# A change to a kernel

A Trainium2 kernel in raw Bass. Each change is traced through the code before it is run; then its result is given, and at the end why.

## The inputs

From the reference program:

~~~python
D_MODEL = 1024
BATCH = 1
SEQ = 256
DEPTH = 1
CHUNK = 64
POOL_GROUPS = 4
POOL_WINDOWS = (2, 4, 8, 16)
POOL_WIDTH = D_MODEL // 2
POOL_GROUP_DIM = POOL_WIDTH // POOL_GROUPS
SB_HEAD_DIM = 64
SB_HEADS = D_MODEL // 128
SB_WIDTH = SB_HEADS * SB_HEAD_DIM
SB_BLOCK = 128
MEM_LEN = 256
X_HEADS = 4
X_HEAD_DIM = D_MODEL // 16
X_WIDTH = X_HEADS * X_HEAD_DIM
N_BRANCHES = 3
D_FF = -(-8 * D_MODEL // (3 * 256)) * 256
RMS_EPS = 1e-6
IN_WIDTH = POOL_WIDTH + 3 * SB_WIDTH + X_WIDTH + N_BRANCHES * D_MODEL
HEAD_DIM = 64
MOBA_HEADS = 8
MOBA_BLOCK = 256
MOBA_TOPK = 3
DSA_HEADS = 8
DSA_MAX_TOPK = 256
IDX_HEADS = 8
IDX_DIM = 64
N_GROUPS = 4
EXPERTS_PER_GROUP = 8
N_EXPERTS = N_GROUPS * EXPERTS_PER_GROUP
EXPERT_TOPK = 2
EXPERT_FF = 512
DISPATCH_BLOCK = 256
Q_CHUNK = 128
ROPE_THETA = 10000.0
NEG = -1e30
MOBA_WIDTH = MOBA_HEADS * HEAD_DIM
DSA_WIDTH = DSA_HEADS * HEAD_DIM
IDX_SCALE = (IDX_HEADS * IDX_DIM) ** -0.5
IN_COLS = sum(IN_SIZES)
def setup_inputs(seed=0):
    out = dict(first_inputs(seed))
    for name, value in second_inputs(seed + 1).items():
        if name != "x":
            out[name + "_2"] = value
    return out
def setup_inputs(seed=0):
    import zlib
    import numpy as np
    out = dict(_drawn_inputs(seed))
    spreads = {}
    factors = {'pool_scale': 2.792,
     'norm_mem': 6.942,
     'norm_ffn_post': 3.063,
     'g_mix_2': 4.26,
     'g_ffn_2': 4.033,
     'b_group_2': 8.0,
     'b_expert_2': 16.01,
     'g_final_2': 8.093}
    for name, (base, spread) in spreads.items():
        noise = np.random.default_rng([zlib.crc32(name.encode()), seed]).standard_normal(out[name].shape)
        drawn = base * np.exp(spread * noise) if base else spread * noise
        out[name] = __import__('jax').numpy.asarray(drawn.astype(out[name].dtype))
    for name, factor in factors.items():
        out[name] = (out[name] * factor).astype(out[name].dtype)
    return out
~~~

## The kernel

This version passes the check below. Parts that the changes do not touch are left out, as marked.

~~~python
import numpy as np
import concourse.bass as bass
from concourse import mybir
F32 = mybir.dt.float32
F32R = mybir.dt.float32r
I32 = mybir.dt.int32
ACT = mybir.ActivationFunctionType
ALU = mybir.AluOpType
AX = mybir.AxisListType
P = 128
T = 256
TB = T // P
D = 1024
KC = D // P
DH = 64
HEADS = 8
X_HEADS = 4
FF = 2816
UNIT = 2048
UC = 256
# ... lines 21 to 26 stand in the diff
EFF = 512
SLOTS = 32
QUAD = 4
WINDOWS = (2, 4, 8, 16)
# ... lines 31 to 37 stand in the diff
TABLE_W = _at
def make_table():
    t = np.zeros((P, TABLE_W), np.float32)
    def put(name, value):
        a, b = TABLE[name]
        t[:, a:b] = value
    i, j = np.arange(P)[:, None], np.arange(P)[None, :]
    put("ident", i == j)
    put("later", i > j)
    put("before", i < j)
# ... lines 48 to 53 left out
    put("rotate", rot)
    put("keep", np.concatenate([i < j, np.ones((P, P)), i < j], 1))
    put("hide", np.where(np.concatenate([j <= i, np.ones((P, P), bool), j <= i], 1), 0.0, NEG))
# ... lines 57 to 59 left out
    put("sin", np.tile(np.sin(ang), (1, 2)))
    put("slot", np.arange(SLOTS)[None, :])
    put("rev", EXPERTS - np.arange(EXPERTS)[None, :])
    put("revg", GROUPS - np.arange(GROUPS)[None, :])
# ... lines 64 to 76 left out
def unit_plan(a):
    units = []
    def add(name, w, c0, kc=KC, cols=UC, k0=0, **more):
        src = w[k0 * P:(k0 + kc) * P, c0:c0 + cols].rearrange("(c p) n -> p c n", p=P)
# ... lines 81 to 97 left out
    def add_down(i):
        src = down[i * UC:(i + 1) * UC, :].rearrange("(c p) n -> p c n", p=P)
# ... lines 100 to 107 left out
    src = w2.rearrange("(c p) n -> p c n", p=P)
    units.append(dict(name="kiwi", kc=KC, cols=136, form="K",
                      src=[(0, DH, src[:, :, 3584:3584 + DH]), (DH, 136, src[:, :, 3584:3656])]))
# ... lines 111 to 125 left out
def step_plan(units):
# ... lines 127 to 181 left out
    assert not waiting
# ... lines 183 to 209 left out
def layers_kernel(nc, a, table, windows, out):
# ... lines 211 to 216 left out
    at = base
    def put(name, shape, dt):
        nonlocal at
        t = nc.alloc_sbuf_tensor_at(name, shape, dt, offset=at)
        at += -(-4 * int(np.prod(shape[1:])) // 32) * 32
        return t
    SLOT_B = 4 * UNIT
    arena_at = at
    arena = put("arena", [P, 12, UNIT], F32)
    ring = arena[:, 1:4, :]
    split_at = at
    w_hi = put("w_hi", [P, 3, UNIT], F32R)
    w_lo = put("w_lo", [P, 3, UNIT], F32R)
    split_end = at
    x_at = at
    x_hi = put("x_hi", [P, KC, T], F32R)
    x_lo = put("x_lo", [P, KC, T], F32R)
    o_at = at
    o_hi = put("o_hi", [P, 10, T], F32R)
    o_lo = put("o_lo", [P, 10, T], F32R)
# ... lines 237 to 242 stand in the diff
    stat = put("stat", [P, 8, 8], F32)
    sq_part = put("sq_part", [P, TB, 4], F32)
    minus_half = put("minus_half", [P, TB], F32)
    w_route = put("w_route", [P, KC, 36], F32)
    b_route = put("b_route", [P, 36], F32)
    softmax = put("softmax", [P, 16], F32)
    index_w = put("index_w", [P, TB, 8], F32)
    best8 = put("best8", [P, TB, 8], F32)
    passes_i = put("passes_i", [P, 1], I32)
    assert at <= nc.sbuf_usable_end, (at, nc.sbuf_usable_end)
    def const(name):
        lo, hi = TABLE[name]
        return tab[:, lo:hi]
    ident = const("ident")
# ... lines 257 to 259 left out
    def temp(name, shape, dt=F32, at_=None):
        nonlocal where
        if at_ is None:
            at_ = where
            where += 4 * int(np.prod(shape[1:]))
            assert where <= temp_end, name
        return nc.alloc_sbuf_tensor_at(name, shape, dt, offset=at_)
# ... lines 267 to 278 left out
    win = temp("win", [P, 4, CAUSAL], at_=arena_at)
    pool_w_sb = temp("pool_w_sb", [P, 4, P])
    mixed = temp("mixed", [P, 4, T], at_=gates_at + 16384 + 1024)
    x_f = temp("x_f", [P, KC, T], at_=gates_at)
    rstd_row = temp("rstd_row", [P, T], at_=arena_at + 6144)
    junk = temp("junk", [P, D], at_=temp_at)
    mem_tok = temp("mem_tok", [P, TB, D], at_=gates_at + 8192)
    rows = temp("rows", [36, P], at_=gates_at + 16384 + 5120)
    y_tok = temp("y_tok", [P, TB, D], at_=gates_at + 8192)
# ... lines 288 to 290 left out
    kb, qb = (temp(n, [P, 4, T]) for n in ("kb", "qb"))
    vb = temp("vb", [P, TB, 512])
    ki = temp("ki", [P, T])
    score = temp("score", [P, CAUSAL])
    work = temp("work", [P, CAUSAL])
    qi, ka, qa = (temp(n, [P, 4, T]) for n in ("qi", "ka", "qa"))
    va = temp("va", [P, TB, 512])
    assert where == arena_at + 10 * SLOT_B
    gates2 = temp("gates2", [P, 16, T])
# ... lines 300 to 305 stand in the diff
        nonlocal mo
        size = -(-4 * int(np.prod(shape[1:])) // 32) * 32
        if where is None:
            where = mo
            mo += size
        assert mo <= split_end, name
        return nc.alloc_sbuf_tensor_at(name, shape, dt, offset=where)
    assert o_end - o_at >= 16384 + 4096
    y_quad = moe("y_quad", [P, D], where=o_at + 16384)
# ... lines 315 to 323 stand in the diff
    gate_e = moe("gate_e", [P, TB, EXPERTS])
    rank = moe("rank", [P, TB, EXPERTS])
    slot_no = moe("slot_no", [P, SLOTS])
    one_hot = moe("one_hot", [P, TB, P])
    gated_hot = moe("gated_hot", [P, TB, P])
    gate_T = moe("gate_T", [P, T])
    xg = moe("xg", [P, KC, P])
    silu_e = moe("silu_e", [P, P])
    hid = moe("hid", [P, P])
    hid_T = moe("hid_T", [P, P])
    ps = nc.alloc_psum_tensor("ps", [P, 8, 512], F32)
# ... lines 335 to 339 left out
        bank = {"g": 0, "u": 1}.get(x["name"], turn % 2)
# ... lines 341 to 347 left out
    even_w, odd_w = ([slots(s, b) for s, b in zip(at3, (KC, KC, 4))] for at3 in SLOT_OF)
    third_w = [t[:, :, :].rearrange("p s (c n) -> p (s c) n", c=b // 2) for t, b in zip(third, (KC, KC, 4))]
    def sem(name):
        return nc.alloc_semaphore(name)
    landed = [sem(f"unit_landed{i}") for i in range(3)]
    hi_ready, lo_ready = sem("w_hi_ready"), sem("w_lo_ready")
    unit_done = sem("unit_done")
    out_act, out_dve = sem("unit_out_act"), sem("unit_out_dve")
    in_mem, in_rows, in_ident, in_table, in_win, in_mix = (
        sem(f"in_{n}") for n in ("mem", "rows", "ident", "table", "windows", "mix"))
    in_x = [sem("in_x0"), sem("in_x1")]
    in_gain = [sem("in_gain0"), sem("in_gain1")]
    h_ready, sq_ready, y_half, sq_half = sem("h_ready"), sem("sq_part_ready"), sem("ffn_y_half"), sem("ffn_sq_half")
    row_done, f_ready, xh_ready, x_ready = sem("rstd_row_done"), sem("x_f_ready"), sem("x_hi_ready"), sem("x_ready")
    half_ready, sig_ready = sem("minus_half_ready"), sem("gate_sigmoid")
    row_kept, gate2_scaled = sem("row_kept"), sem("gate2_scaled")
    gate_out, up_out = sem("ffn_gate_out"), sem("ffn_up_out")
    sum_ready, sum_hi, n3_ready = sem("merge_sum_ready"), sem("merge_hi"), sem("n3_ready")
    hg_ready, route_T, route_out = sem("hg_ready"), sem("route_T"), sem("route_out")
    vec_T = sem("vec_T")
    sq_done, mean_done, root_done, norm_T = (sem(n) for n in ("sq_done", "mean_done", "rstd_done", "norm_T"))
    pool_w, pool_mixed, pool_p, pool_out = (sem(n) for n in ("pool_w", "pool_mixed", "pool_p", "pool_out"))
    z_done, prep_done, exp_done, mid_ready, mid_done, expo_ready, a_done, right_ready, o_done, pair_out = (
        sem(n) for n in ("z_done", "prep_done", "exp_done", "mid_ready", "mid_done", "expo_ready", "a_done",
                         "right_ready", "o_done", "pair_out"))
    merged_ready = sem("merged_ready")
    act_hi, act_ready = sem("ffn_act_hi"), sem("ffn_act_ready")
# ... lines 375 to 381 stand in the diff
    in_third3 = [sem(f"third_w{n}_in") for n in (1, 3, 2)]
    route_in, route_exp = sem("route_in"), sem("route_exp")
    xg_part, hot_part, slot_moved = sem("xg_part"), sem("hot_part"), sem("slot_moved")
    hot_ready, xg_done, xg_ready, gt_done, gt_ready = (sem(n) for n in ("hot_ready", "xg_done", "xg_ready",
                                                                        "gt_done", "gt_ready"))
    e_w1 = sem("e_w1")
    e_up, e_silu, e_hid, e_T, e_hidT, e_y, e_yA, e_yD = (sem(n) for n in (
        "e_up", "e_silu", "e_hid", "e_T", "e_hidT", "e_y", "e_y_act", "e_y_dve"))
    comb_done, comb_added = sem("comb_done"), [sem("comb_added0"), sem("comb_added1")]
    fin_ready, fin_out = sem("final_ready"), sem("final_out")
    def landings(u):
        return 16 * sum(len(units[v]["src"]) for v in range(u % 3, u + 1, 3))
# ... lines 394 to 416 left out
    norm_event, post_event, moe_event, last_event = (0, 1, 3, 5), (2, 4), 6, 7
# ... lines 418 to 427 left out
    def _(sp):
        def load(u):
# ... lines 430 to 432 left out
            dst = ring[:, u % 3, 0:kc * cols].rearrange("p (c n) -> p c n", c=kc)
            for c0, c1, src in units[u]["src"]:
                sp.dma_start(dst[:, :, c0:c1], src).then_inc(landed[u % 3], 16)
        for tb in range(TB):
# ... lines 437 to 445 left out
        with sp.Fori(2, NF - 1) as i:
            addresses = [sp.snap(i * UC), sp.snap(i * UC + FF), sp.snap(i * 2 - 2)]
            freed = [sp.snap(i * 3 + (S2 - 3 + j - 2)) for j in range(3)]
            for j in range(3):
                s = (S2 + j) % 3
                sp.wait_ge(lo_ready, freed[j])
                if j < 2:
                    dst = ring[:, s, :].rearrange("p (c n) -> p c n", c=KC)
                    src = up_v[:, :, bass.ds(addresses[j], UC)]
                else:
                    dst = ring[:, s, :].rearrange("p (c n) -> p c n", c=2)
                    src = down_v[:, bass.ds(addresses[j], 2), :]
                sp.dma_start(dst, src).then_inc(landed[s], 16)
# ... lines 459 to 461 left out
        def expert_load(e, places, which, landing):
            src = sources[which][:, bass.ds(e, 1), :, :].rearrange("p e c n -> p (e c) n")
            sp.dma_start(places[which], src).then_inc(landing, 16)
# ... lines 465 to 500 left out
        for tb in range(TB):
            sp.wait_ge(fin_ready, tb + 1)
            sp.dma_start(out[0, P * tb:P * tb + P, :], n3[:, tb, :]).then_inc(fin_out, 16)
        sp.wait_ge(fin_out, 32)
    @block.gpsimd
    def _(pool):
# ... lines 507 to 520 left out
        def add_up(layer):
            g, n, u0 = ((gates, 8, first["merge"]), (gates2, 8, second_merge))[layer]
            for j in range(4):
                for b in (1, 2)[:2 - layer]:
                    u = u0 + (4 + 2 * j + b - 1 if layer == 0 else 4 + j)
                    total = g[:, 2 * j:2 * j + 2, :].rearrange("p a b -> p (a b)")
# ... lines 527 to 529 left out
                    nc.gpsimd.tensor_tensor(total, total, part, ALU.add).then_inc(sum_ready, 1)
# ... lines 531 to 533 left out
        for c0, n, w, b in ((0, GROUPS, "w_group_2", "b_group_2"), (GROUPS, EXPERTS, "w_expert_2", "b_expert_2")):
            pool.dma_start(w_route[:, :, c0:c0 + n], a[w][0].rearrange("(c p) n -> p c n", p=P))\
                .then_inc(in_route, 16)
            pool.dma_start(b_route[:, c0:c0 + n], a[b][0].partition_broadcast(P)).then_inc(in_route, 16)
# ... lines 538 to 555 left out
    def _(pe):
        mm = nc.tensor.matmul
# ... lines 558 to 579 left out
        def dense(x, bank, hi, lo, part_ready=None):
# ... lines 581 to 636 left out
        def row(n):
            pe.wait_ge(root_done, norm_event[n] + 1)
            for tb in range(TB):
                scale = stat[:, norm_event[n], 6 + tb:7 + tb].to_broadcast([P, P])
# ... lines 641 to 648 left out
        def norm(n):
# ... lines 650 to 658 left out
            if n == 0:
                pe.wait_ge(in_rows, 80)
                nc.tensor.transpose(ps[:, 7, 0:36], rows[:, :], ident[0:36, 0:36]).then_inc(vec_T, 1)
# ... lines 662 to 678 left out
        def middle(k, lo):
# ... lines 680 to 682 left out
            m, src = ps[:, (6, 2)[k % 2], :], prob_b[k % 2]
            if kind(k) == "sb":
                later = const("later")
# ... lines 686 to 712 left out
        def route_logits(r):
            pe.wait_ge(route_out, r + 1)
            if r == 0:
                pe.wait_ge(in_route, 64)
# ... lines 717 to 722 left out
        for step, *arg in plan:
# ... lines 724 to 744 left out
            elif step == "pool_window":
# ... lines 746 to 748 left out
                for g in range(4):
                    dst = ps[:, 6, T * g:T * g + T] if g < 2 else ps[:, 7, T * (g - 2):T * (g - 2) + T]
# ... lines 751 to 754 left out
            elif step == "pool_mix":
                pe.wait_ge(pool_mixed, 1)
                pe.wait_ge(in_mix, 16)
                for g in range(4):
                    dst = ps[:, 6, T * g:T * g + T] if g < 2 else ps[:, 7, T * (g - 2):T * (g - 2) + T]
# ... lines 760 to 785 left out
            elif step == "rope":
# ... lines 787 to 791 left out
                mm(ps[:, 7, 0:n], const("rotate"), prob_b[r % 2][:, 0:n], start=True, stop=True)\
                    .then_inc(rot_done, 1)
            elif step == "index":
                pe.wait_ge(rope_done, 3)
                for i in (arg[0], arg[0] + 1):
# ... lines 797 to 800 left out
                    mm(ps[:, bank, 0:P], q[:, 0:P], kk[:, 0:P], start=True, stop=True)
                    mm(ps[:, bank, P:CAUSAL], q[:, P:T], kk, start=True, stop=True).then_inc(ix_z, 1)
            elif step == "route":
# ... lines 804 to 807 left out
                for tb in range(TB):
                    for c in range(2):
                        last = nc.tensor.transpose(ps[:, 2 + r, T * c + P * tb:T * c + P * tb + P],
                                                   n3[:, tb, UC * r + P * c:UC * r + P * c + P], ident)
                last.then_inc(route_T, 1)
            elif step == "memory":
                if arg[0] == 0:
                    row(1)
            elif step in ("finish", "topk", "select", "sigmoid"):
                pass
# ... lines 818 to 830 stand in the diff
            if not looped:
                pe.wait_ge(n3_ready, 2)
# ... lines 833 to 839 stand in the diff
            for tb in range(TB):
                last = nc.tensor.transpose(ps[:, 0, P * tb:P * tb + P], gated_hot[:, tb, :], ident)
            last.then_inc(gt_done, 1)
            pe.wait_ge(xg_part, q + 1)
            pe.wait_ge(xg_ready, q + 1)
            for e in range(QUAD):
                if looped:
                    places, landing = (even_w, odd_w)[e % 2], landed_w[e % 2]
# ... lines 848 to 852 left out
                done = pe.snap(e0 + e) if looped else e
                for n in range(2):
                    pe.wait_ge(landing[n], arrived)
                    for c in range(KC):
                        for g in range(4):
                            last = mm(ps[SLOTS * g:SLOTS * g + SLOTS, 4 + e % 2, P * n:P * n + P],
                                      xg[:, c, SLOTS * e:SLOTS * e + SLOTS], places[n][:, c, P * g:P * g + P],
                                      start=c == 0, stop=c == KC - 1, tile_position=(0, SLOTS * g))
                    last.then_inc((e_w1, e_up)[n], 1)
                pe.wait_ge(e_hid, done + 1)
                nc.tensor.transpose(ps[:, 6, 0:P], hid[:, :], ident).then_inc(e_T, 1)
# ... lines 864 to 885 left out
    def _(act):
        chain = [0]
        fn = nc.scalar.activation
        def link(ins):
            chain[0] += 1
            ins.then_inc(act_chain, 1)
            act.wait_ge(act_chain, chain[0])
        nc.scalar.add_instruction(mybir.InstLoadActFuncSet(act_func_set_id=EXP_AND_LN, ins=[], outs=[],
                                                           name=nc.get_next_instruction_name()))
        act.dma_start(ident, table[:, 0:P]).then_inc(in_ident, 16)
# ... lines 896 to 906 left out
        def split_one(u):
# ... lines 908 to 912 left out
            fn(w_hi[:, u % 3, 0:n], ring[:, u % 3, 0:n], ACT.Copy).then_inc(hi_ready, 1)
        def split_ffn(i, j):
# ... lines 915 to 920 left out
            fn(w_hi[:, s, :], ring[:, s, :], ACT.Copy).then_inc(hi_ready, 1)
        copies = {"mk": mk, "q": q1, "k": k1, "xq": xq}
        tokens = {"mv": mv, "p": p_tok, "v": v1, "vb": vb, "va": va}
        def evacuate(u):
# ... lines 925 to 928 left out
            if name in copies:
                scale = 0.125 if name in ("q", "xq") else 1.0
                dst = copies[name][:, 2 * j:2 * j + 2, :].rearrange("p a b -> p (a b)")
                fn(dst, full, ACT.Copy, scale=scale).then_inc(out_act, 1)
            elif name in tokens:
                dst = tokens[name]
# ... lines 935 to 937 left out
                else:
                    for tb in range(TB):
                        ins = fn(dst[:, tb, UC * j:UC * j + UC], full[:, UC * tb:UC * tb + UC], ACT.Copy,
                                 scale=stat[:, norm_event[3], 6 + tb:7 + tb])
                        link(ins) if tb == 0 else ins.then_inc(out_act, 1)
            elif name in ("gate", "gate2"):
                dst = (gates if name == "gate" else gates2)[:, 2 * j:2 * j + 2, :]
                fn(dst.rearrange("p a b -> p (a b)"), full, ACT.Copy).then_inc(out_act, 1)
            elif name == "kiwi":
                act.wait_ge(sq_done, 4)
                link(fn(score_b[0][0:8, 0:T], full[0:8, T:2 * T], ACT.Copy, scale=512.0 ** -0.5))
                fn(prob_b[0][:, 0:T], full[:, 0:T], ACT.Copy).then_inc(out_act, 1)
            elif name in ROPED:
# ... lines 951 to 953 left out
                fn(prob_b[r % 2][:, :], full, ACT.Copy).then_inc(out_act, 1)
            else:
                raise ValueError(name)
        def squares(event, src, ready, junk=junk):
# ... lines 958 to 961 left out
        def norm_hi(n, g):
            act.wait_ge(f_ready, 4 * n + g + 1)
            fn((x_hi, o_hi)[n][:, 2 * g:2 * g + 2, :].rearrange("p a b -> p (a b)"),
               x_f[:, 2 * g:2 * g + 2, :].rearrange("p a b -> p (a b)"), ACT.Copy).then_inc(xh_ready, 1)
        def column_squares(src, j, count, junk=junk):
# ... lines 967 to 970 left out
        def scores(k):
            s = k % 2
            if kind(k) == "sb":
# ... lines 974 to 978 left out
                fn(score_b[s][:, 0:CAUSAL], score_b[s][:, 0:CAUSAL], ACT.Ln, bias=1.0).then_inc(exp_done, 1)
            else:
                act.wait_ge(prep_done, k - 7)
                scale = 1.0 if kind(k) == "x" else 0.125
                c = (0, T, 2 * T) if kind(k) == "x" else (0, P, CAUSAL)
                src = ps[:, 4 + s, :] if kind(k) == "x" else score_b[s]
# ... lines 985 to 989 left out
        def middle(k):
            if k >= 12:
                act.wait_ge(mid_done, k + 1)
                fn(right_b[k % 2][:, 0:CAUSAL], ps[:, (6, 2)[k % 2], 0:CAUSAL], ACT.Copy).then_inc(right_ready, 1)
            if kind(k) == "sb":
                act.wait_ge(expo_ready, k + 1)
                fn(right_b[k % 2][:, 0:CAUSAL], expo_b[k % 2][:, 0:CAUSAL], ACT.Exp).then_inc(a_done, 1)
        used = 0
        for step, *arg in plan:
# ... lines 999 to 1010 left out
            elif step == "residual":
# ... lines 1012 to 1023 left out
                for g in range(4):
                    act.wait_ge(norm_T, 4 * n + g + 1)
                    for c in (2 * g, 2 * g + 1):
                        ins = fn(x_hi[:, c, :], ps[:, 2 + g, T * (c % 2):T * (c % 2) + T], ACT.Copy,
                                 scale=vec[:, gain_at[n] + c:gain_at[n] + c + 1])
# ... lines 1029 to 1051 left out
            elif step == "sigmoid":
# ... lines 1053 to 1056 left out
                for b, j in arg[1]:
                    part = g[:, 8 * b + 2 * j:8 * b + 2 * j + 2, :].rearrange("p a b -> p (a b)")
                    fn(part, part, ACT.Sigmoid).then_inc(sig_ready, 1)
            elif step == "finish":
# ... lines 1061 to 1063 left out
                fn(x_hi[:, 2 * j:2 * j + 2, :].rearrange("p a b -> p (a b)"),
                   g[:, 2 * j:2 * j + 2, :].rearrange("p a b -> p (a b)"), ACT.Copy).then_inc(sum_hi, 1)
# ... lines 1066 to 1077 left out
            elif step == "index":
                for i in (arg[0], arg[0] + 1):
# ... lines 1080 to 1082 left out
                    fn(score_b[i % 2][:, 0:CAUSAL], ps[:, 4 + i % 2, 0:CAUSAL], ACT.Relu).then_inc(ix_relu, 1)
            elif step == "ffn":
                def gate(i):
                    act.wait_ge(gate_out, i + 1)
                    fn(silu_g[:, :], silu_g[:, :], ACT.Silu).then_inc(out_act, 1)
                def triple(i):
                    for j in range(3):
                        split_ffn(i, j)
                        if j == 0:
                            gate(i)
                for j in range(2):
                    split(G0 + j + 2)
                    if j == 0:
                        gate(0)
                ffn_loop(act, triple)
# ... lines 1098 to 1106 stand in the diff
        def quad_body(q):
            e0 = act.snap(q * QUAD) if not isinstance(q, int) else 0
            act.wait_ge(xg_done, q + 1)
            fn(xg[:, 0:4, :].rearrange("p a b -> p (a b)"), ps[:, 2, :], ACT.Copy).then_inc(xg_part, 1)
            act.wait_ge(gt_done, q + 1)
            fn(gate_T[:, :], ps[:, 0, 0:T], ACT.Copy).then_inc(gt_ready, 1)
            for e in range(QUAD):
                act.wait_ge(e_up, e0 + (e + 1))
                fn(silu_e[:, :], ps[:, 4 + e % 2, 0:P], ACT.Silu).then_inc(e_silu, 1)
                act.wait_ge(e_y, e0 + (e + 1))
                for g in (0, 1):
                    fn(y_quad[SLOTS * e:SLOTS * e + SLOTS, UC * g:UC * g + UC],
                       ps[SLOTS * g:SLOTS * g + SLOTS, 7, 0:UC], ACT.Copy).then_inc(e_yA, 1)
# ... lines 1120 to 1122 left out
        with act.Fori(1, n_pass * (EXPERTS // QUAD)) as q:
            quad_body(q)
        act.wait_ge(comb_done, n_pass * (EXPERTS // QUAD * TB))
        squares(last_event, h, lambda tb: act.wait_ge(comb_added[tb], n_pass * (EXPERTS // QUAD)), y_quad)
    @block.vector
    def _(dve):
        chain = [0]
        v = nc.vector
        def link(ins):
            chain[0] += 1
            ins.then_inc(dve_chain, 1)
            dve.wait_ge(dve_chain, chain[0])
# ... lines 1135 to 1139 left out
        def split_one(u):
            n = units[u]["kc"] * units[u]["cols"]
            dve.wait_ge(hi_ready, u + 1)
            v.tensor_tensor(w_lo[:, u % 3, 0:n], ring[:, u % 3, 0:n], w_hi[:, u % 3, 0:n].bitcast(F32),
                            ALU.subtract).then_inc(lo_ready, 1)
# ... lines 1145 to 1176 left out
        def norm_lo(n, g):
# ... lines 1178 to 1180 left out
            v.tensor_tensor(flat(lo[:, part, :]), flat(x_f[:, part, :]), flat(hi[:, part, :]).bitcast(F32),
                            ALU.subtract).then_inc(x_ready, 1)
# ... lines 1183 to 1185 left out
        def post(n):
# ... lines 1187 to 1189 left out
            else:
                dve.wait_ge(unit_done, G0 + 3 * NF)
                dve.wait_ge(in_gain[1], 16)
                for i, tb in enumerate((1, 0)):
                    if i:
                        dve.wait_ge(sq_half, 2)
                    for half in range(2):
                        v.tensor_tensor(y_tok[:, tb, 512 * half:512 * half + 512], ps[:, 4 + 2 * tb + half, :],
                                        gain_rows[1][:, 512 * half:512 * half + 512], ALU.mult).then_inc(y_half, 1)
# ... lines 1199 to 1209 left out
            for g in range(6):
                if g < 4:
                    cols = slice(UC * g, UC * g + UC)
                    for tb in range(TB):
                        v.scalar_tensor_tensor(h[:, tb, cols], y_tok[:, tb, cols],
                                               stat[:, post_event[n], 6 + tb:7 + tb], h[:, tb, cols], ALU.mult,
                                               ALU.add).then_inc(h_ready, 1)
# ... lines 1217 to 1221 left out
        def maxima(k):
            kd, z, s = kind(k), ps[:, 4 + k % 2, :], k % 2
            dve.wait_ge(z_done, k + 1)
            if kd != "sb":
# ... lines 1226 to 1228 left out
                else:
                    hide = const("hide") if kd == "moba" else score[:, :]
# ... lines 1231 to 1235 left out
                v.tensor_scalar(softmax[:, 8 * s:8 * s + 2], softmax[:, 8 * s + 4:8 * s + 6],
                                -1.0 if kd == "x" else -0.125, None, ALU.mult).then_inc(prep_done, 1)
        def take_middle(k):
            m = ps[:, (6, 2)[k % 2], :]
            dve.wait_ge(mid_done, k + 1)
            if kind(k) == "sb":
                v.tensor_tensor(expo_b[k % 2][:, 0:CAUSAL], expo_b[k % 2][:, 0:CAUSAL], m[:, 0:CAUSAL],
                                ALU.subtract).then_inc(expo_ready, 1)
# ... lines 1244 to 1246 left out
        def take_pair(k):
            if k % 2:
# ... lines 1249 to 1251 left out
                v.tensor_tensor(o_lo[:, c, :], o, o_hi[:, c, :].bitcast(F32), ALU.subtract).then_inc(pair_out, 1)
        def weights(k):
            kd, z, s = kind(k), ps[:, 4 + k % 2, :], k % 2
            dve.wait_ge(exp_done, k + 1)
            if kd == "sb":
# ... lines 1257 to 1259 left out
                v.tensor_tensor(soft, soft, const("keep"), ALU.mult).then_inc(mid_ready, 1)
# ... lines 1261 to 1267 left out
        def keep_past(k):
            if kind(k) == "sb":
                dve.wait_ge(a_done, k + 1)
                right = right_b[k % 2][:, 0:CAUSAL]
                v.tensor_tensor(right, right, const("keep"), ALU.mult).then_inc(right_ready, 1)
        def merge(u):
# ... lines 1274 to 1278 left out
            v.tensor_tensor(part, part, ps[:, bank_of[u], :], ALU.mult).then_inc(out_dve, 1)
        def finish(j, layer):
            count = 4 * layer + j + 1
            dve.wait_ge(sum_hi, count)
            v.tensor_tensor(flat(x_lo[:, 2 * j:2 * j + 2, :]), flat((gates, gates2)[layer][:, 2 * j:2 * j + 2, :]),
                            flat(x_hi[:, 2 * j:2 * j + 2, :]).bitcast(F32), ALU.subtract).then_inc(merged_ready, 1)
        roped = {"qi": qi, "kb": kb, "qb": qb, "ka": ka, "qa": qa}
        def rope(r, u):
# ... lines 1287 to 1289 left out
            dst = ki[:, :] if r == 0 else flat(roped[name][:, 2 * units[u]["j"]:2 * units[u]["j"] + 2, :])
            link(v.tensor_tensor(expo_b[s][:, 0:n], prob_b[s][:, 0:n], const("cos")[:, 0:n], ALU.mult))
            dve.wait_ge(rot_done, r + 1)
            link(v.tensor_tensor(right_b[s][:, 0:n], ps[:, 7, 0:n], const("sin")[:, 0:n], ALU.mult))
            v.tensor_tensor(dst, expo_b[s][:, 0:n], right_b[s][:, 0:n], ALU.add).then_inc(rope_done, 1)
        def ffn():
            def gate(i, done):
# ... lines 1297 to 1299 left out
                v.tensor_tensor(halves(silu_g[:, :]), halves(ps[:, 0, :]), row_twice, ALU.mult).then_inc(gate_out, 1)
            def up(i, done):
                dve.wait_ge(unit_done, done)
                v.tensor_tensor(halves(act_f[:, :]), halves(ps[:, 1, :]), row_twice, ALU.mult).then_inc(out_dve, 1)
                dve.wait_ge(out_dve, i + (outs(G0 - 1, True) + 1))
                dve.wait_ge(out_act, i + (outs(G0 - 1, False) + 1))
                v.tensor_tensor(act_f[:, :], act_f[:, :], silu_g[:, :], ALU.mult).then_inc(up_out, 1)
                dve.wait_ge(up_out, i + 1)
            def parts(i):
# ... lines 1309 to 1311 left out
                v.tensor_tensor(lo, act_f[:, :], hi.bitcast(F32), ALU.subtract).then_inc(act_ready, 1)
# ... lines 1313 to 1331 left out
        v.memset(ones[:, :], 1.0).then_inc(dve_chain, 1)
        chain[0] += 1
        used = 0
        for step, *arg in plan:
# ... lines 1336 to 1375 left out
            elif step == "unit":
# ... lines 1377 to 1395 left out
                elif units[u]["name"] == "out2":
# ... lines 1397 to 1405 left out
                    v.tensor_tensor(n3[:, :, UC * j:UC * j + UC], part, gain, ALU.mult).then_inc(hg_ready, 1)
            elif step == "pool_mix":
                dve.wait_ge(pool_p, 1)
                for g in range(4):
                    src = ps[:, 6 + g // 2, T * (g % 2):T * (g % 2) + T]
# ... lines 1411 to 1431 left out
            elif step == "route":
                r = arg[0]
                dve.wait_ge(route_T, r + 1)
# ... lines 1435 to 1437 left out
            elif step == "index":
                for i in (arg[0], arg[0] + 1):
                    dve.wait_ge(ix_relu, i + 1)
                    for tb, (c0, c1) in enumerate(columns):
                        w, src = index_w[:, tb, i:i + 1], score_b[i % 2][:, c0:c1]
                        if i == 0:
                            ins = v.tensor_scalar(score[:, c0:c1], src, w, None, ALU.mult)
                        else:
                            ins = v.scalar_tensor_tensor(score[:, c0:c1], src, w, score[:, c0:c1], ALU.mult, ALU.add)
                        link(ins) if tb == 0 else ins.then_inc(ix_acc, 1)
                    dve.wait_ge(ix_acc, i + 1)
                if arg[0] == 6:
                    link(v.tensor_tensor(work[:, :], score[:, :], const("hide"), ALU.add))
            elif step == "topk":
                for tb, (c0, c1) in enumerate(columns):
                    link(v.max(best8[:, tb, :], work[:, c0:c1]))
                    link(v.match_replace(work[:, c0:c1], best8[:, tb, :], work[:, c0:c1], TAKEN))
            elif step == "select":
# ... lines 1456 to 1461 stand in the diff
        dve.wait_ge(in_route, 64)
        for tb in range(TB):
            link(v.scalar_tensor_tensor(logits[:, tb, :], ps[:, 6 + tb, 0:36], stat[:, moe_event, 6 + tb:7 + tb],
# ... lines 1465 to 1518 stand in the diff
            dve.wait_ge(passes_ready, 1)
        def quad_body(q, i, again=None):
            looped = not isinstance(q, int)
            e0 = dve.snap(q * QUAD) if looped else 0
            at_e = dve.snap(i * QUAD) if looped else i * QUAD
            slots = slot_no[:, :].unsqueeze(1).to_broadcast([P, QUAD, SLOTS])
            if again is not None:
                dve.wait_ge(slot_moved, again)
            for tb in range(TB):
                mine = rank[:, tb, bass.ds(at_e, QUAD)].unsqueeze(2).to_broadcast([P, QUAD, SLOTS])
# ... lines 1529 to 1534 stand in the diff
                ins = v.tensor_tensor(gated_hot[:, tb, :].rearrange("p (e s) -> p e s", e=QUAD), hot, gate, ALU.mult)
            ins.then_inc(hot_ready, 1)
            if not looped:
                count_passes()
            dve.wait_ge(xg_done, q + 1)
            v.tensor_copy(flat(xg[:, 4:8, :]), ps[:, 3, :]).then_inc(xg_ready, 1)
            for e in range(QUAD):
                done = dve.snap(e0 + (e + 1)) if looped else e + 1
                dve.wait_ge(e_silu, done)
                v.tensor_tensor(hid[:, :], silu_e[:, :], ps[:, 4 + e % 2, P:2 * P], ALU.mult).then_inc(e_hid, 1)
# ... lines 1545 to 1550 left out
            for tb in range(TB):
                dve.wait_ge(comb_done, q * 2 + (tb + 1))
                for half in range(2):
                    part = h[:, tb, 512 * half:512 * half + 512]
                    ins = v.tensor_tensor(part, part, ps[:, 2 * tb + half, :], ALU.add)
# ... lines 1556 to 1558 left out
        with dve.Fori(1, EXPERTS // QUAD) as i:
            quad_body(i, i)
        n_pass = dve.value_load(passes_i[0:1, 0:1], min_val=1, max_val=T // SLOTS)
        with dve.If(n_pass > 1):
            with dve.Fori(1, n_pass) as again:
                v.tensor_scalar(slot_no[:, :], slot_no[:, :], float(SLOTS), None, ALU.add).then_inc(slot_moved, 1)
# ... lines 1565 to 1568 left out
        for tb in range(TB):
# ... lines 1570 to 1573 left out
        for tb in range(TB):
# ... lines 1575 to 1597 left out
~~~

## The check

Each version is built for the chip and then run in the instruction-level simulator with its race detector on. The run must end, and the outputs must be finite and agree with the reference within bounds. A version can fail by a data race, a semaphore race, a deadlock, NaN or inf, wrong values, a read of memory that it has not written, or a refusal by the build. The simulator fills memory that was never written with NaN and refuses most reads of bytes that still belong to an earlier tile.

## Change 1, to the kernel above

~~~diff
--- before.py
+++ after.py
@@ -21,6 +21,7 @@
 EPS = 1e-6
 NEG = -1e30
 TAKEN = -3e38
+PAD = -2.5e38
 TOPK = T // 4
 GROUPS, PER_GROUP = 4, 8
 EXPERTS = GROUPS * PER_GROUP
@@ -31,7 +32,7 @@
 CAUSAL = P + T
 TABLE = {}
 _at = 0
-for _name, _n in (("ident", P), ("later", P), ("before", P), ("rotate", P), ("keep", CAUSAL), ("hide", CAUSAL),
+for _name, _n in (("ident", P), ("before", P), ("later", P), ("rotate", P), ("keep", CAUSAL), ("hide", CAUSAL),
                   ("cos", 2 * T), ("sin", 2 * T), ("slot", SLOTS), ("rev", EXPERTS), ("revg", GROUPS), ("steps", 8)):
     TABLE[_name] = (_at, _at + _n)
     _at += _n
@@ -237,6 +238,7 @@
     o_end = at
     h = put("h", [P, TB, D], F32)
     gain_rows = [put(f"gain_row{i}", [P, D], F32) for i in range(2)]
+    tab_at = at
     tab = put("tab", [P, TABLE_W], F32)
     vec = put("vec", [P, 36], F32)
     ones = put("ones", [P, P], F32)
@@ -300,6 +302,8 @@
     third = [nc.alloc_sbuf_tensor_at(f"third_w{n}", [P, 2, UNIT], F32, offset=o)
              for n, o in ((1, x_at), (3, split_at), (2, split_at + 2 * SLOT_B))]
     n3 = nc.alloc_sbuf_tensor_at("n3", [P, TB, D], F32, offset=o_at)
+    assert TABLE["sin"][1] - TABLE["later"][0] == TB * D
+    n3g = nc.alloc_sbuf_tensor_at("n3g", [P, TB, KC, P], F32, offset=tab_at + 4 * TABLE["later"][0])
     n3T = nc.alloc_sbuf_tensor_at("n3T", [P, KC, T], F32, offset=o_at + 8192)
     mo = split_at + 4 * SLOT_B
     def moe(name, shape, dt=F32, where=None):
@@ -315,9 +319,9 @@
     logits = moe("logits", [P, TB, 36])
     exp_in = moe("exp_in", [P, TB, 36])
     exp_out = moe("exp_out", [P, TB, 36])
-    masked_e = moe("masked_e", [P, TB, EXPERTS])
-    pick = moe("pick", [P, TB, EXPERTS])
-    pick_one = moe("pick_one", [P, TB, EXPERTS])
+    masked_e = moe("masked_e", [P, TB, EXPERTS + 6])
+    left_e = moe("left_e", [P, TB, EXPERTS + 6])
+    top2 = moe("top2", [P, TB, 8])
     pick_g = moe("pick_g", [P, TB, GROUPS])
     r_s = moe("r_s", [P, 16, TB])
     chosen = moe("chosen", [P, TB, EXPERTS])
@@ -375,7 +379,7 @@
     rot_done, rope_done, wi_T = sem("rot_done"), sem("rope_done"), sem("wi_out")
     ix_z, ix_relu, ix_acc = sem("index_z"), sem("index_relu"), sem("index_acc")
     act_chain, dve_chain = sem("act_chain"), sem("dve_chain")
-    in_route = sem("in_route")
+    in_route, count_done = sem("in_route"), sem("count_done")
     logit_done, route_sel, rank_done, passes_ready = (sem(n) for n in ("logit_done", "route_sel", "rank_done",
                                                                        "passes_ready"))
     landed_w = [[sem(f"{parity}_w{n}") for n in (1, 3, 2)] for parity in ("even", "odd")]
@@ -818,13 +822,14 @@
             else:
                 raise ValueError(step)
         route_logits(3)
+        for _ in range(16):
+            mm(ps[:, 2, 0:P], ones[:, :], ident, start=True, stop=True)
         pe.wait_ge(route_sel, 1)
-        before = const("before")
-        mm(ps[:, 1, 0:EXPERTS], before, chosen[:, 0, :], start=True, stop=True)
-        mm(ps[:, 1, EXPERTS:2 * EXPERTS], before, chosen[:, 1, :], start=True, stop=False)
-        mm(ps[:, 1, EXPERTS:2 * EXPERTS], ones[:, :], chosen[:, 0, :], start=False, stop=True)
-        mm(ps[:, 1, 64:64 + EXPERTS], ones[:, :], chosen[:, 0, :], start=True, stop=False)
-        mm(ps[:, 1, 64:64 + EXPERTS], ones[:, :], chosen[:, 1, :], start=False, stop=True).then_inc(rank_done, 1)
+        mm(ps[:, 1, 0:2 * EXPERTS], const("before"), chosen[:, :, :].rearrange("p b e -> p (b e)"), start=True,
+           stop=False)
+        mm(ps[:, 1, EXPERTS:2 * EXPERTS], ones[:, :], chosen[:, 0, :], start=False, stop=True).then_inc(rank_done, 1)
+        mm(ps[:, 5, 0:EXPERTS], ones[:, :], chosen[:, 0, :], start=True, stop=False)
+        mm(ps[:, 5, 0:EXPERTS], ones[:, :], chosen[:, 1, :], start=False, stop=True).then_inc(count_done, 1)
         def quad_body(q):
             looped = not isinstance(q, int)
             e0 = pe.snap(q * QUAD) if looped else 0
@@ -833,7 +838,7 @@
             pe.wait_ge(hot_part, q * 2 + 2)
             for c in range(KC):
                 for tb in range(TB):
-                    last = mm(ps[:, 2 + c // 4, P * (c % 4):P * (c % 4) + P], n3[:, tb, c:D:KC],
+                    last = mm(ps[:, 2 + c // 4, P * (c % 4):P * (c % 4) + P], n3g[:, tb, c, :],
                               one_hot[:, tb, :], start=tb == 0, stop=tb == 1)
             last.then_inc(xg_done, 1)
             pe.wait_ge(hot_ready, q + 1)
@@ -1098,9 +1103,9 @@
                 split(S2 + 3 * (NF - 1) + 2)
                 used = G0 + 3 * NF
         act.wait_ge(root_done, moe_event + 1)
-        act.wait_ge(route_T, 4)
         for tb in range(TB):
-            fn(n3[:, tb, :], n3[:, tb, :], ACT.Copy, scale=stat[:, moe_event, 6 + tb:7 + tb]).then_inc(n3_ready, 1)
+            fn(n3g[:, tb, :, :], n3[:, tb, :].rearrange("t (p c) -> t c p", c=KC), ACT.Copy,
+               scale=stat[:, moe_event, 6 + tb:7 + tb]).then_inc(n3_ready, 1)
         act.wait_ge(route_in, 1)
         fn(exp_out[:, :, :].rearrange("p a b -> p (a b)"), exp_in[:, :, :].rearrange("p a b -> p (a b)"), ACT.Exp)\
             .then_inc(route_exp, 1)
@@ -1456,6 +1461,9 @@
                 link(v.tensor_scalar(score[:, :], work[:, :], TAKEN / 2, NEG, ALU.is_gt, ALU.mult))
                 link(v.tensor_tensor(score[:, :], score[:, :], const("hide"), ALU.add))
         dve.wait_ge(hg_ready, 4)
+        v.memset(masked_e[:, :, EXPERTS:], PAD)
+        v.memset(top2[:, :, :], PAD)
+        link(v.tensor_scalar(slot_no[:, :], const("slot"), 1.0, None, ALU.add))
         dve.wait_ge(sq_ready, 8)
         gather_squares(moe_event, 4)
         dve.wait_ge(logit_done, 1)
@@ -1465,54 +1473,49 @@
                                         b_route[:, :], ALU.mult, ALU.add))
         def wide(x, n):
             return x.unsqueeze(2).to_broadcast([P, TB, n])
-        def per_token(x, n):
-            return x.unsqueeze(1).to_broadcast([P, TB, n])
         def tt(dst, a_, b_, op):
             link(v.tensor_tensor(dst, a_, b_, op))
-        def biggest(dst, src, n):
-            link(v.tensor_reduce(dst, src, AX.X, ALU.max))
-        def first_of(dst, src, top, rev, n, place):
-            tt(dst, src, wide(top, n), ALU.is_equal)
-            tt(dst, dst, per_token(rev, n), ALU.mult)
-            biggest(place, dst, n)
-            tt(dst, dst, wide(place, n), ALU.is_equal)
-        gmax, place, gsum, best, second, total, share = (r_s[:, i, :] for i in range(7))
+        gmax, place, gsum, _, _, total, share = (r_s[:, i, :] for i in range(7))
         lg, le = logits[:, :, 0:GROUPS], logits[:, :, GROUPS:36]
-        biggest(gmax, lg, GROUPS)
+        link(v.tensor_reduce(gmax, lg, AX.X, ALU.max))
+        tt(pick_g[:, :, :], lg, wide(gmax, GROUPS), ALU.is_equal)
+        tt(pick_g[:, :, :], pick_g[:, :, :], const("revg").unsqueeze(1).to_broadcast([P, TB, GROUPS]), ALU.mult)
+        link(v.tensor_reduce(place, pick_g[:, :, :], AX.X, ALU.max))
+        tt(pick_g[:, :, :], pick_g[:, :, :], wide(place, GROUPS), ALU.is_equal)
+        link(v.tensor_scalar(pick_g[:, :, :], pick_g[:, :, :], 1.0, -NEG, ALU.subtract, ALU.mult))
+        own = pick_g[:, :, :].unsqueeze(3).to_broadcast([P, TB, GROUPS, PER_GROUP])
+        real = masked_e[:, :, 0:EXPERTS]
+        tt(real.rearrange("p b (g e) -> p b g e", g=GROUPS), le.rearrange("p b (g e) -> p b g e", g=GROUPS), own,
+           ALU.add)
+        for tb in range(TB):
+            link(v.max(best8[:, tb, :], masked_e[:, tb, 0:EXPERTS]))
+        link(v.tensor_copy(top2[:, :, 0:2], best8[:, :, 0:2]))
+        for tb in range(TB):
+            link(v.match_replace(left_e[:, tb, :], top2[:, tb, :], masked_e[:, tb, :], TAKEN))
+        v.tensor_scalar(chosen[:, :, :], left_e[:, :, 0:EXPERTS], TAKEN / 2 + PAD / 2, None, ALU.is_lt)\
+            .then_inc(route_sel, 1)
+        dve.wait_ge(route_sel, 1)
         tt(exp_in[:, :, 0:GROUPS], lg, wide(gmax, GROUPS), ALU.subtract)
-        first_of(pick_g[:, :, :], lg, gmax, const("revg"), GROUPS, place)
-        own = pick_g[:, :, :].unsqueeze(3).to_broadcast([P, TB, GROUPS, PER_GROUP])
-        dst, hidden = (t[:, :, :].rearrange("p b (g e) -> p b g e", g=GROUPS) for t in (masked_e, pick))
-        tt(dst, le.rearrange("p b (g e) -> p b g e", g=GROUPS), own, ALU.mult)
-        link(v.tensor_scalar(hidden, own, 1.0, -NEG, ALU.subtract, ALU.mult))
-        tt(dst, dst, hidden, ALU.add)
-        biggest(best, masked_e[:, :, :], EXPERTS)
-        v.tensor_tensor(exp_in[:, :, GROUPS:36], masked_e[:, :, :], wide(best, EXPERTS), ALU.subtract)\
+        v.tensor_tensor(exp_in[:, :, GROUPS:36], real, wide(best8[:, :, 0], EXPERTS), ALU.subtract)\
             .then_inc(route_in, 1)
-        first_of(chosen[:, :, :], masked_e[:, :, :], best, const("rev"), EXPERTS, place)
-        link(v.scalar_tensor_tensor(masked_e[:, :, :], chosen[:, :, :], 2 * NEG, masked_e[:, :, :], ALU.mult,
-                                    ALU.add))
-        biggest(second, masked_e[:, :, :], EXPERTS)
-        first_of(pick_one[:, :, :], masked_e[:, :, :], second, const("rev"), EXPERTS, place)
-        v.tensor_tensor(chosen[:, :, :], chosen[:, :, :], pick_one[:, :, :], ALU.add).then_inc(route_sel, 1)
-        dve.wait_ge(route_sel, 1)
-        link(v.tensor_scalar(slot_no[:, :], const("slot"), 1.0, None, ALU.add))
-        dve.wait_ge(route_exp, 1)
-        link(v.tensor_reduce(gsum, exp_out[:, :, 0:GROUPS], AX.X, ALU.add))
-        link(v.reciprocal(gsum, gsum))
-        link(v.tensor_reduce(total, exp_out[:, :, GROUPS:36], AX.X, ALU.add))
-        link(v.reciprocal(total, total))
-        tt(gate_e[:, :, :], exp_out[:, :, GROUPS:36], wide(total, EXPERTS), ALU.mult)
-        tt(gate_e[:, :, :], gate_e[:, :, :], chosen[:, :, :], ALU.mult)
-        link(v.tensor_reduce(share, gate_e[:, :, :], AX.X, ALU.add))
-        link(v.reciprocal(share, share))
-        tt(share, share, gsum, ALU.mult)
-        tt(gate_e[:, :, :], gate_e[:, :, :], wide(share, EXPERTS), ALU.mult)
         dve.wait_ge(rank_done, 1)
         link(v.scalar_tensor_tensor(flat(rank[:, :, :]), ps[:, 1, 0:2 * EXPERTS], 1.0, flat(chosen[:, :, :]), ALU.add,
                                     ALU.mult))
+        def gate_weights():
+            dve.wait_ge(route_exp, 1)
+            link(v.tensor_reduce(gsum, exp_out[:, :, 0:GROUPS], AX.X, ALU.add))
+            link(v.reciprocal(gsum, gsum))
+            link(v.tensor_reduce(total, exp_out[:, :, GROUPS:36], AX.X, ALU.add))
+            link(v.reciprocal(total, total))
+            tt(gate_e[:, :, :], exp_out[:, :, GROUPS:36], wide(total, EXPERTS), ALU.mult)
+            tt(gate_e[:, :, :], gate_e[:, :, :], chosen[:, :, :], ALU.mult)
+            link(v.tensor_reduce(share, gate_e[:, :, :], AX.X, ALU.add))
+            link(v.reciprocal(share, share))
+            tt(share, share, gsum, ALU.mult)
+            tt(gate_e[:, :, :], gate_e[:, :, :], wide(share, EXPERTS), ALU.mult)
         def count_passes():
-            link(v.tensor_reduce(r_s[:, 8, 0:1], ps[:, 1, 64:64 + EXPERTS], AX.X, ALU.max))
+            dve.wait_ge(count_done, 1)
+            link(v.tensor_reduce(r_s[:, 8, 0:1], ps[:, 5, 0:EXPERTS], AX.X, ALU.max))
             link(v.tensor_scalar(exp_in[:, 0, 0:8], const("steps"), r_s[:, 8, 0:1], None, ALU.is_lt))
             link(v.tensor_reduce(r_s[:, 8, 1:2], exp_in[:, 0, 0:8], AX.X, ALU.add))
             v.tensor_copy(passes_i[:, :], r_s[:, 8, 1:2]).then_inc(passes_ready, 1)
@@ -1529,6 +1532,8 @@
                 hot = one_hot[:, tb, :].rearrange("p (e s) -> p e s", e=QUAD)
                 v.tensor_tensor(hot, slots, mine, ALU.is_equal).then_inc(hot_part, 1)
                 dve.wait_ge(hot_part, q * 2 + (tb + 1))
+            if not looped:
+                gate_weights()
             for tb in range(TB):
                 hot = one_hot[:, tb, :].rearrange("p (e s) -> p e s", e=QUAD)
                 gate = gate_e[:, tb, bass.ds(at_e, QUAD)].unsqueeze(2).to_broadcast([P, QUAD, SLOTS])
~~~

### Trace

1. Hunks in order.
- `PAD = -2.5e38` added.
- Table order becomes ident, before, later, rotate, ...
- `tab_at` recorded; `n3g` laid over `tab` from column `later`.
- `masked_e` and `left_e` become [P,2,38]; `top2` is [P,2,8]; `pick` and `pick_one` go.
- Semaphore `count_done` added.
- PE: 16 matmuls into bank 2, ranks in bank 1, counts in bank 5.
- The gather reads `n3g`.
- ACT drops `act.wait_ge(route_T, 4)` and writes `n3g`.
- DVE: early memsets and `slot_no`, new top-2 selection, `gate_weights` moved into the first quad, `count_passes` reads bank 5.

2. Table span. With CAUSAL = 384: ident 0..128, before 128..256, later 256..384, rotate to 512, keep to 896, hide to 1280, cos to 1792, sin to 2304. 2304 - 256 = 2048 = 2*1024, so the assert holds. `slot`, `revg` and `steps` lie above 2304 and `before` lies below 256, so all late constants survive. `make_table` fills by name, so the swap is consistent. The full table load is not printed.

3. Does the `n3g` write overtake a reader of later, rotate, keep, hide, cos or sin? ACT writes after `act.wait_ge(root_done, moe_event + 1)`. DVE reaches that event's `gather_squares(moe_event, 4)` only after `hg_ready` 4, which follows the attention, rope and select work in the plan. DVE's last `hide` read is linked; PE's uses of `later` and `rotate` feed results that DVE or ACT already consumed. The printed readers are all earlier.

4. Was `route_T` needed? It kept in-place scaling from changing `n3` under PE's transposes. ACT now only reads `n3`, as PE does. The data itself is ready: `root_done` comes after DVE's `hg_ready` 4. The later final write of `n3` follows `comb_done`, which depends on PE's `n3_ready` 2. The removed wait leaves nothing open.

5. Index map. ACT writes `n3g[:, tb, c, p] = n3[:, tb, 8p + c]`. The old operand `n3[:, tb, c:D:KC]` has element p at c + 8p. For c=0, p=0 and c=7, p=127 these give 0 and 1023. Same values. Size is 2*8*128*4 = 8192 bytes, exactly the span. PE waits for `n3_ready` 2 before use.

6. Sixteen extra matmuls write `ps[:, 2, 0:P]`. Route transposes used banks 2 to 5. `route_logits(3)` waits `route_out` 4, so bank 2's copy is finished. `ones` and `ident` are old. The next users of bank 2 are PE's own gather with start=True, then ACT after `xg_done`. DVE reads logits from banks 6 and 7 meanwhile. No bank conflict.

7. Rank sums. The first matmul has start=True over columns 0:64, using contiguous `chosen`; the second adds `ones` times block 0 to 32:64. The bits there are set, so it accumulates. No matmul with `stop=True` writes columns 0:32. Does that make them unreadable? The Trainium skill's PSUM page says `last_mm` acts like flag 0 and that hardware allows a synchronised read of a partial sum. The read waits for `rank_done` on the second matmul. Values match the old ones.

8. Bank 5 counts. The earlier content was evacuated by `route_out` 4. Two matmuls sum both blocks, then increment `count_done`. The dangerous writer is expert e=1 of quad 0, in bank 4+1 = 5. PE enters the expert loop only after `xg_ready` 1; DVE runs `count_passes()`, whose bank-5 reduction is linked, before it increments `xg_ready`. While that reduction runs, PE writes banks 2, 3 or 0. DVE's rank read of bank 1 also no longer meets a count write, because that write is in bank 5.

9. Early moe writes. `mo = split_at + 4*SLOT_B` lies in `w_lo` slots 1 and 2. Could PE still be reading split weights when DVE memsets `masked_e`? The memset follows `hg_ready` 4, raised by evacuating the four `out2` units, the last dense units, so their matmuls are complete. `third_w2` ends at split_at + 4 slots, below `mo`. The three buffers now take 320+320+64 = 704 bytes against 768, so later placements shrink.

10. Do the two unlinked memsets reach their readers? They precede a linked `tensor_scalar` on the same strict FIFO queue, and the kernel already relies on a later DVE increment covering an earlier write: only the last `gated_hot` instruction raises `hot_ready`, and PE reads both blocks. The VectorE page's warning about same-engine read-after-write is met by that semaphore and many intervening operations.

11. Group selection. `pick_g` becomes 1 for the winner and 0 elsewhere; subtract 1, multiply by 1e30 gives 0 or -1e30. Adding `le` leaves 8 real logits and 24 values near -1e30. `v.max` over 32 columns yields eight sorted values; `top2` holds two of them plus six PADs. `masked_e` has 38 - 32 = 6 PAD columns, so each of the six PAD matches lands in 32..37. The two best become -3e38.

12. Threshold: -1.5e38 - 1.25e38 = -2.75e38. -3e38 is below it; -1e30 is not. `chosen` has two ones per token. All constants are finite in fp32. Each step is linked; `route_sel` is waited for before `chosen` is read on DVE.

13. Exponentials. `best8[:, :, 0]` is the maximum, stride 8, broadcast over 32. Hidden entries give exp of about -1e30, zero. `exp_in` is complete when `route_in` rises, since its first part is linked.

14. Moved gates. `gate_e` is first read in the second tb loop of quad 0; `gate_weights()` stands just before it, with linked operations. `count_passes` overwrites `exp_in[:, 0, 0:8]`: could ACT's Exp still read it? `gate_weights` waits `route_exp` 1 first, in the same non-looped quad. It closes.

15. Progress. PE needs `route_sel`, then `hot_part` 2; DVE raises both before waiting for `xg_done`. ACT needs `route_in`, raised before DVE waits for `rank_done`; PE's rank matmuls need only `route_sel`. No cycle. `count_done` is raised once.

16. Weighing: no step leads to a fault. The riskiest new access is the bank-5 count read beside expert e=1, closed by `xg_ready` coming after the linked reduction; next is the `n3g` overlay, closed by `root_done`. What remains is unprinted table readers and columns 0:32, which no matmul with `stop=True` writes. The forecast is a pass.

Verdict before the run: it passes the check (chance of passing: 83 in 100).

### Result

The version passed the check. It also gave the right result on a Trainium2 chip.

## Why change 1 passed

A near version failed with a data race:

~~~text
PsumBankConflict: PSUM bank conflict (core 0): DVE READ(ps) and the earlier PE WRITE(ps) both use PSUM bank 1, partitions 0-31, and nothing orders them: the earlier instruction is PE instruction #4710 and engine DVE is only synchronized with PE instructions through #4708.
Prior Instruction I-4811 :  PE Matmult out=[dt.float32@ps_set+576:[[4096, 128], [1, 32]]] in=[dt.float32@chosen_124_set+32:[[64, 128], [1, 32]], dt.float32@ones_61_set:[[128, 128], [1, 128]]] start_tensor_calc=False stop_tensor_calc=True tile_size=(128, 128) tile_position=(0, 0)  update:S[count_done]++1
[cut]
~~~

From that version to this one:

~~~diff
--- before.py
+++ after.py
@@ -829,6 +829,6 @@
            stop=False)
         mm(ps[:, 1, EXPERTS:2 * EXPERTS], ones[:, :], chosen[:, 0, :], start=False, stop=True).then_inc(rank_done, 1)
-        mm(ps[:, 1, 64:64 + EXPERTS], ones[:, :], chosen[:, 0, :], start=True, stop=False)
-        mm(ps[:, 1, 64:64 + EXPERTS], ones[:, :], chosen[:, 1, :], start=False, stop=True).then_inc(count_done, 1)
+        mm(ps[:, 5, 0:EXPERTS], ones[:, :], chosen[:, 0, :], start=True, stop=False)
+        mm(ps[:, 5, 0:EXPERTS], ones[:, :], chosen[:, 1, :], start=False, stop=True).then_inc(count_done, 1)
         def quad_body(q):
             looped = not isinstance(q, int)
@@ -1516,5 +1516,5 @@
         def count_passes():
             dve.wait_ge(count_done, 1)
-            link(v.tensor_reduce(r_s[:, 8, 0:1], ps[:, 1, 64:64 + EXPERTS], AX.X, ALU.max))
+            link(v.tensor_reduce(r_s[:, 8, 0:1], ps[:, 5, 0:EXPERTS], AX.X, ALU.max))
             link(v.tensor_scalar(exp_in[:, 0, 0:8], const("steps"), r_s[:, 8, 0:1], None, ALU.is_lt))
             link(v.tensor_reduce(r_s[:, 8, 1:2], exp_in[:, 0, 0:8], AX.X, ALU.add))
~~~

The easiest place to break is the split of one PSUM handoff into two. Before the change, `rank_done` sat on the last of five matmuls, so DVE's rank read of bank 1 followed every PE write there. Now it sits on the second matmul, and two count matmuls run after it. DVE reads `ps[:, 1, 0:2 * EXPERTS]` after `dve.wait_ge(rank_done, 1)` alone. `count_done` is awaited only later, in `count_passes()`.

The passing version sends the counts to `ps[:, 5, 0:EXPERTS]`, so they cannot meet that read. The near version kept them at `ps[:, 1, 64:64 + EXPERTS]`. Its message names PE's write at `ps_set+576`, which is 512 + 64, or bank 1 column 64. That write carries `update:S[count_done]++1` as PE #4710, while DVE was synchronised only through #4708. PE #4708 is the matmul that raises `rank_done`, two before #4710, and the count read would have waited for `count_done`, so the DVE read is the rank read. Disjoint columns do not help: the message and the PSUM page both judge by bank and 32-partition quadrant.

Bank 5 is free at both ends. PE waits for `route_out` 4 inside `route_logits(3)`, which comes before the count matmuls. The e=1 expert matmuls, also in bank 5, come after `pe.wait_ge(xg_ready, q + 1)`, and DVE raises `xg_ready` after the linked count reduction.

The trace in hindsight. Step 8 decided it: it noted that the rank read of bank 1 no longer meets a count write, and traced bank 5 to `xg_ready`. It gave that bank 1 point one sentence, though the near version failed exactly there; the handoff through `route_out` and `xg_ready` got the detail. The pass settles, for this build, the doubt about columns 0:32 without `stop=True`; the chip's result was also right. Steps 3, 4, 6, 8 and 9 rest partly on left-out lines: other readers of the table, the final write of `n3`, the route evacuation, and the order of the last dense units.

To carry over. When a completion semaphore moves to an earlier matmul, check that no later PE write that nothing orders against the read it releases shares a PSUM bank and quadrant with that read, even at other columns. For the bank given instead, check its last reader before and its next writer after.
